# A change to a kernel

A Trainium2 kernel in raw Bass. Each change is traced through the code before it is run; then its result is given, and at the end why.

## The inputs

From the reference program:

~~~python
D_MODEL = 1024
BATCH = 1
SEQ = 512
DEPTH = 1
DEC_BATCH = 8
DEC_SEQ = 8
PAST_LEN = 1024
PAGE_SIZE = 128
GLA_HEADS = 4
GLA_DK = 64
GLA_DV = 128
GLA_GATE_RANK = 16
GLA_TAU = 16.0
GLA_CHUNK = 64
NSA_HEADS = 8
NSA_KV_HEADS = 2
NSA_GROUP = NSA_HEADS // NSA_KV_HEADS
NSA_HD = 64
CMP_LEN = 32
CMP_STRIDE = 16
SEL_BLOCK = 64
N_SEL = 8
WINDOW = 512
NSA_QBLOCK = 128
N_EXPERTS = 32
TOP_K = 4
D_EXPERT = 1024
SWIGLU_LIMIT = 7.0
SWIGLU_ALPHA = 1.702
MOE_BLOCK = 128
RMS_EPS = 1e-6
NEG_INF = -1e30
FORCE_SCORE = 1e4
GLA_QK_WIDTH = GLA_HEADS * GLA_DK
GLA_WIDTH = GLA_HEADS * GLA_DV
NSA_WIDTH = NSA_HEADS * NSA_HD
NSA_KV_WIDTH = 2 * NSA_KV_HEADS * NSA_HD
IN_SPLITS = (GLA_QK_WIDTH, GLA_QK_WIDTH, GLA_WIDTH, GLA_WIDTH, GLA_GATE_RANK,
             NSA_WIDTH, NSA_KV_WIDTH, NSA_KV_WIDTH, NSA_KV_WIDTH, 3 * NSA_HEADS)
D_IN = sum(IN_SPLITS)
MIX_WIDTH = GLA_WIDTH + NSA_WIDTH
kernel_name = "hymba_gla_nsa_moe_adaln_step"
~~~

## The kernel

This version passes the check below. Parts that the changes do not touch are left out, as marked.

~~~python
from contextlib import ExitStack
import numpy as np
import concourse.bass as bass
from concourse import mybir
F32 = mybir.dt.float32
F32R = mybir.dt.float32r
BF16 = mybir.dt.bfloat16
I32 = mybir.dt.int32
U32 = mybir.dt.uint32
ALU = mybir.AluOpType
ACT = mybir.ActivationFunctionType
AX = mybir.AxisListType
P = 128
D = 1024
KT = D // P
SEQ = 512
NSEQ, TS = 8, 8
NTOK = SEQ + NSEQ * TS
TILES = [(t * P, P) for t in range(SEQ // P)] + [(SEQ, NSEQ * TS)]
NT = len(TILES)
ST = NT - 1
PAST, PAGE = 1024, 128
GH, DK, DV, GRANK, CHUNK = 4, 64, 128, 16, 64
KVH, GRP, HD = 2, 4, 64
# ... lines 25 to 29 left out
NEG = -1e30
# ... lines 31 to 33 left out
C_KC, C_KS, C_KW = C_NQ + 512, C_NQ + 768, C_NQ + 1024
# ... lines 35 to 38 left out
GAPS = 16
NCMP_P = SEQ // GAPS - 1
NCMP_S = PAST // GAPS - 1
NBLK_S = PAST // 64
# ... lines 43 to 90 left out
    def sem(self, name, carry=False):
        s = self.nc.alloc_semaphore(name=name)
        (self.carried if carry else self.sems).append(s)
        return s
# ... lines 95 to 100 left out
    def take(self, words):
        at = self.top
        self.top += (words + 7) // 8 * 8
        return self.arena[:, at:at + words]
    def const(self, name):
        at, n = CONST_COLS[name]
        return self.consts[:, at:at + n]
class Stack:
    def __init__(self, core, at, end, tensor=None):
        self.tensor, self.at, self.end = core.arena if tensor is None else tensor, at, end
    def take(self, words):
        at = self.at
        self.at += (words + 7) // 8 * 8
        assert self.at <= self.end, (self.at, self.end)
        return self.tensor[:, at:at + words]
def linker(engine, sem):
    count = [0]
    def link(ins):
        count[0] += 1
        ins.then_inc(sem, 1)
        engine.wait_ge(sem, count[0])
    return link
def bcast(ap, dim, n):
    shape = list(ap.shape)
    return ap.unsqueeze(dim).to_broadcast(shape[:dim] + [n] + shape[dim:])
def project(core):
    nc, io, ps = core.nc, core.io, core.psum
    mod, proj, x, consts = core.mod, core.proj, core.x, core.consts
    ident = core.const("ident")
    own = Stack(core, core.z0, ARENA)
    CH = KT * CW
    landing, low, high = (core.named(name, own.at + at * CH, n * CH)
                          for name, at, n in (("w_in_landing", 0, 3), ("w_in_low", 0, 3), ("w_in_high", 3, 2)))
# ... lines 134 to 160 left out
    C_PS, ADA, XT = 0, 1, 4
# ... lines 162 to 164 left out
    s_win = [core.sem(f"win_in{i}") for i in range(3)]
# ... lines 166 to 173 left out
    core.s_const = s_const
    core.mod_d = nc.dram_tensor("modulation", [9, 6 * D], F32).ap()
# ... lines 176 to 396 left out
QN, KSF, KWF, GQF, GKF, GAF, NF = 0, 4, 5, 6, 8, 10, 11
def gla(core):
    nc, io, ps = core.nc, core.io, core.psum
    proj, feat, mix = core.proj, core.feat, core.mix
    ident = core.const("ident")
    own = Stack(core, core.z0, core.z1)
# ... lines 403 to 413 left out
    ss = own.take(NSEQ * 2 * DV).rearrange("p (b j v) -> p b j v", b=NSEQ, j=2)
# ... lines 415 to 422 left out
    s_zero, s_ft, s_fa, s_fd = (core.sem(n) for n in ("gla_zeroed", "feat_ps", "feat_by_act", "feat_by_dve"))
# ... lines 424 to 429 left out
    core.s_kvout = core.sem("kv_stored")
    core.n_kvout = 0
# ... lines 432 to 688 left out
    own = Stack(core, 0, core.z_consts)
    core.phi = own.take(2 * GAPS * P).rearrange("p (c l n) -> p c l n", c=2, l=GAPS)
    early = own.take(SLOTS // 2 * 512).rearrange("p (u n) -> p u n", u=SLOTS // 2)
    core.pages = [early[:, i, :] for i in range(SLOTS // 2)]
    core.pe_in = own.take(P)
    core.page_no = own.take(64).bitcast(I32)
    core.s_phi, core.s_pageno = (core.sem(n, carry=True) for n in ("phi_in", "page_numbers_in"))
    core.s_page = [[core.sem(f"page_in{i}_{u}", carry=True) for u in range(2)] for i in range(SLOTS)]
# ... lines 697 to 700 left out
    cache = core.io["cache_cmp"].rearrange("a n t c h d -> (a n) t (c h d)")
    eng.dma_start(core.pages[i % SLOTS][:, 256 * u:256 * u + 256],
                  cache[bass.ds(page, 1), :, :].rearrange("n t c -> (n t) c")).then_inc(core.s_page[i % SLOTS][u], 16)
def compress(core):
    nc, io, ps = core.nc, core.io, core.psum
    proj, ident = core.proj, core.const("ident")
    own = Stack(core, core.z0, core.z1)
    NB = NCMP_S
    core.kc = own.take((NSEQ + 1) * NB).rearrange("p (s n) -> p s n", n=NB)
    core.vc = own.take((NSEQ + 1) * P).rearrange("p (s n) -> p s n", n=P)
    kc, vc = core.kc, core.vc
    core.z_att = own.at
    phi, pe_in = core.phi, core.pe_in
    late = own.take(SLOTS // 2 * 512).rearrange("p (u n) -> p u n", u=SLOTS // 2)
    core.pages = pages = core.pages + [late[:, i, :] for i in range(SLOTS // 2)]
# ... lines 716 to 722 left out
    ROUNDS = ([("prompt", c) for c in range(2)] + [("pe", 0)] + [("tile", i) for i in range(NTILE // 2)]
              + [("tile", i) for i in range(NTILE // 2, NTILE // 2 + 4)] + [("v", 0), ("v", NSEQ)]
              + [("tile", i) for i in range(NTILE // 2 + 4, NTILE)] + [("v", HALF)])
    number = {x: n for n, x in enumerate(ROUNDS)}
    FIRST = number[("tile", NTILE // 2)]
    LAST = number[("v", HALF)]
    s_tr, s_tra, s_trd = (core.sem(n) for n in ("rounds_ps", "rounds_by_act", "rounds_by_dve"))
# ... lines 730 to 733 left out
        kind, i = ROUNDS[n]
        src = ps[:, n % 4, :]
# ... lines 736 to 750 left out
    with nc.Block() as block:
# ... lines 752 to 767 left out
            def turn(n):
                kind, i = ROUNDS[n]
                if n >= 4:
                    evacuated(pe, n - 4)
                out = ps[:, n % 4, :]
                if kind == "prompt":
                    for t in range(ST):
                        last = pe.transpose(out[:, t * P:(t + 1) * P], proj[:, t, C_KC + i * P:C_KC + (i + 1) * P], ident)
                elif kind == "pe":
                    pe.wait_ge(core.s_phi, 160)
                    last = pe.transpose(out[:, 0:2 * CL], pe_in[0:2 * CL, :], ident[0:2 * CL, 0:2 * CL])
                elif kind == "tile":
                    for u in range(2):
                        pe.wait_ge(core.s_page[i % SLOTS][u], 16 * (i // SLOTS + 1))
                        for c in range(2):
                            last = pe.transpose(out[:, c * 256 + u * P:c * 256 + (u + 1) * P],
                                                pages[i % SLOTS][:, 256 * u + c * P:256 * u + (c + 1) * P], ident)
                else:
                    pe.wait_ge(s_vt, {0: 1, NSEQ: 2, HALF: 3}[i])
                    seqs, nb = (1, NCMP_P) if i == NSEQ else (HALF, NCMP_S)
                    for s in range(seqs):
                        last = pe.transpose(out[0:nb, s * P:(s + 1) * P], vT[:, i + s, 0:nb], ident)
                last.then_inc(s_tr, 1)
# ... lines 791 to 812 left out
        def _(act):
            def copy(o, s):
                return act.activation(o, s, ACT.Copy)
            def move_half(half):
                n = subs(half)
                for g in range(4):
# ... lines 819 to 823 left out
                    act.activation(part[to, c, 0:n], ps[of, 4 + g, 0:n], ACT.Copy).then_inc(s_part, 1)
            def finish(half):
                for c, dst in enumerate((kc, vT)):
                    act.wait_ge(s_whole, 4 * half + 2 * c + 2)
# ... lines 828 to 832 left out
                    act.activation(out, blocks, ACT.Identity, bias=pe_bias).then_inc(s_vt if c else s_kc, 1)
                    if half == 0:
                        act.activation(dst[:, NSEQ, 0:NCMP_P], whole[:, 0, c, SUB_P:SUB_P + NCMP_P], ACT.Identity,
                                       bias=pe_bias).then_inc(s_vt if c else s_kc, 1)
            for n in range(0, FIRST, 2):
                evacuate(act, n, copy).then_inc(s_tra, 1)
            move_half(0)
            finish(0)
            for n in range(FIRST + FIRST % 2, LAST, 2):
                evacuate(act, n, copy).then_inc(s_tra, 1)
            move_half(1)
            finish(1)
            if LAST % 2 == 0:
                evacuate(act, LAST, copy).then_inc(s_tra, 1)
        @block.vector
        def _(dve):
            def add_halves(half):
                n = subs(half)
                for g in range(4):
                    c, h = divmod(g, 2)
                    dve.wait_ge(s_part, 4 * half + g + 1)
                    rows = slice(64 * h, 64 * h + 64)
                    dve.tensor_tensor(whole[rows, half, c, 0:n - 1], ps[rows, 4 + g, h:n - 1 + h],
                                      part[rows, c, 1 - h:n - h], ALU.add).then_inc(s_whole, 1)
# ... lines 857 to 859 left out
            for n in range(FIRST + 1 - FIRST % 2, LAST, 2):
                evacuate(dve, n, dve.tensor_copy).then_inc(s_trd, 1)
            add_halves(1)
# ... lines 863 to 868 stand in the diff
    core.table = top.take(64).bitcast(I32)
# ... lines 870 to 886 stand in the diff
    past_buffers(core)
    own = Stack(core, core.z_att, core.z_past)
    core.gates = own.take(NT * 24).rearrange("p (t n) -> p t n", t=NT)
    core.identb = own.take(P // 2).bitcast(BF16)
    core.maskb = own.take((P + 256 + 8 + 8 * NCMP_P) // 2).bitcast(BF16)
    core.z_samp = own.at
    gates, identb, maskb = core.gates, core.identb, core.maskb
    identx, causalx = own.take(P // 2).bitcast(BF16), own.take(P // 2).bitcast(BF16)
    kzc = own.take(KVH * NCMP_P)
    pp = own.take(2 * 2 * KVH * SEQ).rearrange("p (u b h n) -> p u b h n", u=2, b=2, h=KVH)
    pc = own.take(2 * KVH * NCMP_P).rearrange("p (u h n) -> p u h n", u=2, h=KVH)
    pT = own.take(2 * KVH * SEQ).rearrange("p (b h n) -> p b h n", b=2, h=KVH)
    pTc = own.take(KVH * P).rearrange("p (h n) -> p h n", h=KVH)
    oT = own.take(3 * P).rearrange("p (b n) -> p b n", b=3)
    mx = own.take(2 * 6).rearrange("p (u n) -> p u n", u=2)
    su = own.take(2 * 6).rearrange("p (u n) -> p u n", u=2)
    co = own.take(2 * 6).rearrange("p (u n) -> p u n", u=2)
    tmp = own.take(6 * HD).rearrange("p (b n) -> p b n", b=6)
    NU = (SEQ // P) * GRP
    SC = HD ** -0.5
    NR = 5
    BACK, TURN, OUT, CMP = 4, 5, 7, 3 * P
    s_zero, s_prep, s_ge = core.sem("prompt_kzc_zeroed"), core.sem("prompt_prep"), core.sem("gates_exp")
    s_scc, s_sc = core.sem("prompt_cmp_scores"), [core.sem("prompt_sel_scores"), core.sem("prompt_win_scores")]
    s_mc, s_m = core.sem("prompt_cmp_max"), [core.sem("prompt_sel_max"), core.sem("prompt_win_max")]
# ... lines 912 to 917 left out
    def moved(eng, k):
        u, r = divmod(k, NR)
        if r % 2 == 0:
            eng.wait_ge(s_pta, 3 * u + r // 2 + 1)
        else:
            eng.wait_ge(s_ptd, 2 * u + r // 2 + 1)
    def move(eng, u, r, copy):
        k = NR * u + r
        eng.wait_ge(s_pt, k + 1)
        if r == 0:
            return copy(pTc[0:NCMP_P], ps[0:NCMP_P, TURN + k % 2, 0:KVH * P].rearrange("p (h n) -> p h n", h=KVH))
        b, h = divmod(r - 1, KVH)
        return copy(pT[:, b, h, 0:keys_of(u)], ps[:, TURN + k % 2, 0:keys_of(u)])
    with nc.Block() as block:
        @block.gpsimd
        def _(pool):
            for h in range(KVH):
# ... lines 935 to 949 stand in the diff
                return act.activation(o, s, ACT.Copy)
            act.activation(gates[:, 0:ST, :], proj[:, 0:ST, C_NG:C_NG + 24], ACT.Exp, scale=-1.0)
            act.activation(gates[0:64, ST, :], proj[0:64, ST, C_NG:C_NG + 24], ACT.Exp, scale=-1.0).then_inc(s_ge, 1)
            def exp_cmp(u):
                act.wait_ge(s_mc, u + 1)
                for h in range(KVH):
                    last = act.activation(pc[:, u % 2, h, :], ps[:, BACK, CMP + h * NCMP_P:CMP + (h + 1) * NCMP_P], ACT.Exp,
                                          scale=SC, bias=mx[:, u % 2, h:h + 1], accum_out=su[:, u % 2, h:h + 1])
                last.then_inc(s_pc, 1)
            def exps(u, b):
                nk = keys_of(u)
                act.wait_ge(s_m[b], u + 1)
                for h in range(KVH):
                    i = 2 + 2 * b + h
                    last = act.activation(pp[:, u % 2, b, h, 0:nk], ps[:, 2 * b + h, 0:nk], ACT.Exp, scale=SC,
                                          bias=mx[:, u % 2, i:i + 1], accum_out=su[:, u % 2, i:i + 1])
                last.then_inc(s_p[b], 1)
            def copy_out(u):
                act.wait_ge(s_o, u + 1)
                copy(oT, ps[:, OUT, 0:3 * P].rearrange("p (b n) -> p b n", b=3)).then_inc(s_oc, 1)
            exp_cmp(0)
            exps(0, 0)
            for u in range(NU):
# ... lines 973 to 975 left out
                move(act, u, 0, copy).then_inc(s_pta, 1)
# ... lines 977 to 979 left out
                for r in (2, 4):
                    move(act, u, r, copy).then_inc(s_pta, 1)
            copy_out(NU - 1)
        @block.vector
        def _(dve):
            link = linker(dve, s_dve)
            dve.wait_ge(s_zero, 2)
# ... lines 987 to 1000 left out
            def negated(m):
                return dve.tensor_scalar(m, m, -SC, BIG, ALU.mult, ALU.min)
# ... lines 1003 to 1054 left out
        def _(pe):
# ... lines 1056 to 1098 left out
            def values(u):
                if u >= 1:
                    pe.wait_ge(s_oc, u)
                nb = u // GRP + 1
                moved(pe, NR * u)
                for h in range(KVH):
                    pe.matmul(ps[64 * h:64 * h + 64, OUT, 0:P], vc[0:NCMP_P, NSEQ, h * HD:(h + 1) * HD], pTc[0:NCMP_P, h, :],
                              start=True, stop=True)
                for b in range(2):
                    moved(pe, NR * u + 2 * b + 1)
                    moved(pe, NR * u + 2 * b + 2)
                    c0 = (C_KS, C_KW)[b] + P
                    for kb in range(nb):
                        for h in range(KVH):
                            last = pe.matmul(ps[64 * h:64 * h + 64, OUT, (1 + b) * P:(2 + b) * P],
                                             proj[:, kb, c0 + h * HD:c0 + (h + 1) * HD], pT[:, b, h, kb * P:(kb + 1) * P],
                                             start=(kb == 0), stop=(kb == nb - 1))
                last.then_inc(s_o, 1)
            def back(u):
                pe.wait_ge(s_oc, u + 1)
                pe.wait_ge(s_pc, min(u + 3, NU))
# ... lines 1120 to 1128 left out
            for u in range(NU):
                if u + 1 < NU:
                    scores(u + 1, 0)
                for r in range(NR):
                    to_key_major(u, r)
                    if r == 1 and u + 1 < NU:
                        score_cmp(u + 1)
                if u + 1 < NU:
# ... lines 1137 to 1139 left out
                values(u)
            back(NU - 1)
def sample_attention(core):
    nc, io, ps = core.nc, core.io, core.psum
# ... lines 1144 to 1176 stand in the diff
    s_dve = core.sem("dve_p5")
    def evacuate(eng, n, copy):
        kind, i, r = rounds[n]
        src = ps[:, T0 + n % 3, :]
        eng.wait_ge(s_tr, n + 1)
        if kind == "p":
            rows = 64 if r == 2 else P
            nb = 3 if r == 2 else 4
# ... lines 1185 to 1192 stand in the diff
        @block.sync
        def _(sp):
            sp.dma_start(gate_d, gates[0:R, ST, :]).then_inc(s_gd, 16)
            sp.wait_ge(s_gd, 16)
# ... lines 1197 to 1204 stand in the diff
            sp.dma_start(mix[0:R, ST, 512:1024].rearrange("p (q d) -> p q d", d=HD),
                         nsa_d.rearrange("h g b t d -> (b t) (h g) d")).then_inc(s_back, 16)
            sp.wait_ge(s_back, 16)
        @block.gpsimd
        def _(pool):
# ... lines 1210 to 1255 stand in the diff
                for g in range(GRP):
# ... lines 1257 to 1312 stand in the diff
                if n >= 3:
                    m = n - 3
                    pe.wait_ge(s_ea if by_act(m) else s_ed, sum(by_act(x) == by_act(m) for x in range(m + 1)))
# ... lines 1316 to 1358 stand in the diff
                        pe.wait_ge(s_es, i + 1)
                        pe.wait_ge(s_ew, i + 1)
# ... lines 1361 to 1400 stand in the diff
    own = Stack(core, core.pf, core.z1)
    core.gate2 = own.take(2 * D).rearrange("p (w n) -> p w n", w=2)
    core.blocks = own.take(NSLOT + 5).bitcast(I32)
    core.z_moe = own.at
    mixT = own.take(KT * NTOK).rearrange("p (k n) -> p k n", k=KT)
    wout = own.take(KT * D).rearrange("p (k n) -> p k n", k=KT)
    gate2 = core.gate2
    slot = own.take(NT * TOPK).bitcast(I32).rearrange("p (t j) -> p t j", t=NT)
# ... lines 1409 to 1412 left out
    gffn, br, junk = own.take(D), own.take(NE), own.take(D)
# ... lines 1414 to 1417 left out
    v8 = own.take(NT * 8).rearrange("p (t e) -> p t e", t=NT)
# ... lines 1419 to 1435 left out
    core.h2_d = nc.dram_tensor("h2_rows", [NTOK + BLK, D], F32).ap()
    core.ffn_d = nc.dram_tensor("ffn_rows", [NTOK + BLK, D], F32).ap()
    core.slot_d = nc.dram_tensor("slot_rows", [NSLOT * BLK, 2], I32).ap()
    core.bias_d = nc.dram_tensor("bias_parts", [NE, 3, 3 * D], BF16).ap()
    (s_w, s_wo, s_b, s_rt, s_exp, s_exps, s_exd, s_mt, s_mta, s_mtd, s_yp, s_res, s_rs, s_h, s_hd, s_hd1, s_htp, s_ht, s_lp,
     s_lg, s_nv, s_ew, s_ohr, s_rk, s_cnt, s_slot, s_blk, s_fill, s_bp, s_bo, s_wb, s_tok, s_zero, s_zo) = (core.sem(n) for n in (
         "g_ffn_in", "w_out_in", "biases_in", "router_in", "prompt_mod_in", "sample_mod_in", "scales_ready", "mixT_ps",
         "mixT_by_act", "mixT_by_dve", "y_ps", "residual", "rstd2_ready", "h2_ready", "h2_out0", "h2_out1", "h2T_ps",
         "h2T_ready", "logits_ps", "logits_ready", "neg_max", "weights_exp", "chosen", "ranks_ps", "ranks_read",
         "slots_ready", "blocks_ready", "filler_ready", "bias_parts", "bias_out", "bf16_consts", "fillers_out", "zero_ready", "zeros_out"))
# ... lines 1446 to 1448 left out
    core.w, core.mats, core.s_w = expert_weights(core)
    with nc.Block() as block:
        @block.sync
        def _(sp):
            sp.dma_start(wout, io["w_out"].rearrange("a (p k) n -> (a p) k n", k=KT)).then_inc(s_wo, 16)
            for t, (t0, n) in enumerate(TILES):
                src = io["x_prompt"][0, t0:t0 + n, :] if t < ST else io["x_sample"].rearrange("b t d -> (b t) d")
# ... lines 1456 to 1590 left out
            dve.tensor_copy(beforeb, core.const("before"))
# ... lines 1592 to 1673 left out
    core.moe = Stack(core, 0, words, core.named("expert_buffers", core.z_moe, words))
# ... lines 1675 to 1683 left out
    nc, ps = core.nc, core.psum
# ... lines 1685 to 1690 left out
    own = core.moe
    ident, one = own.take(P), own.take(1)
    w, s_w = core.w, core.s_w
    bias = own.take(2 * 512 // 2).bitcast(BF16).rearrange("p (m n) -> p m n", m=2)
# ... lines 1695 to 1717 left out
        number = j if prev is None else first_of(prev) + j
        return w[:, quarter % LANDING], quarter, number
    def used_blocks(eng, n=4):
# ... lines 1721 to 1848 left out
            def turn(src, sem):
                v = src.rearrange("s (p k) -> s k p", k=KT)
                for kt in range(KT):
                    last = pe.transpose(ps[:, TB + kt // 4, (kt % 4) * P:(kt % 4 + 1) * P], v[:, kt, :], ident)
                last.then_inc(sem, 1)
# ... lines 1854 to 2018 left out
    own = Stack(core, core.z_moe, ARENA)
# ... lines 2020 to 2077 left out
        core = Core(nc, ctx, io)
        core.x = core.take(NT * D).rearrange("p (t d) -> p t d", t=NT)
        core.mod = core.take(3 * 512).rearrange("p (b n) -> p b n", b=3)
        core.z_consts = core.top
        core.consts = core.take(N_CONST_A + N_CONST_B)
        core.pf = core.top
        core.proj_flat = core.take(NT * DIN)
        core.proj = core.proj_flat.rearrange("p (t n) -> p t n", t=NT)
        core.z0, core.z1 = core.top, core.top + ZONE
        mixed = Stack(core, core.z1, ARENA)
        core.mix = mixed.take(NT * D).rearrange("p (t d) -> p t d", t=NT)
        core.feat = mixed.take(NF * NTOK).rearrange("p (i n) -> p i n", i=NF)
# ... lines 2090 to 2092 left out
def kernel(**inputs):
# ... lines 2094 to 2097 left out
    for name in INPUTS:
        a = np.ascontiguousarray(inputs[name])
        arrays["in_" + name] = a
        io[name] = nc.dram_tensor("in_" + name, a.shape, mybir.dt.from_np(a.dtype), kind="ExternalInput").ap()
    arrays["consts"] = CONST_ARRAY
    io["consts"] = nc.dram_tensor("consts", CONST_ARRAY.shape, F32, kind="ExternalInput").ap()
    for i, shape in enumerate(OUTPUTS):
        io[f"out_{i}"] = nc.dram_tensor(f"out_{i}", shape, F32, kind="ExternalOutput").ap()
# ... lines 2106 to 2108 left out
~~~

## The check

Each version is built for the chip and then run in the instruction-level simulator with its race detector on. The run must end, and the outputs must be finite and agree with the reference within bounds. A version can fail by a data race, a semaphore race, a deadlock, NaN or inf, wrong values, a read of memory that it has not written, or a refusal by the build. The simulator fills memory that was never written with NaN and refuses most reads of bytes that still belong to an earlier tile. The race detector takes semaphore waits and drains, with what follows from them, as order. Queue order serves between TensorE's matmuls and transposes, except in the row-tile case below; on another engine it does not order a compute instruction's write after an earlier compute instruction's read, whatever the distance. It also counts as data races, when nothing orders them, two engines on one PSUM bank and 32-partition quadrant, reads included; two matmuls from different row tiles of one tiling mode into one bank and quadrant; and two Pool instructions in which different Q7 cores both read or both write the same 16 partitions, the cores being counted from each operand's start partition. A wait on an engine's compute instruction covers its earlier compute instructions. Most reads of SBUF or PSUM bytes last written under another tensor's name are refused, padding included.

## Change 1, to the kernel above

~~~diff
--- before.py
+++ after.py
@@ -863,6 +863,7 @@
             if LAST % 2 == 1:
                 evacuate(dve, LAST, dve.tensor_copy).then_inc(s_trd, 1)
 BIG = 1e28
+HELD = 6
 def past_buffers(core):
     core.z_past = core.z1 - 4 * PAST // PAGE * 256 - 64
     top = Stack(core, core.z_past, core.z1)
@@ -870,17 +871,27 @@
     core.sel = top.take(4 * PAST // PAGE * 256).rearrange("p (u k n) -> p u k n", u=4, k=PAST // PAGE)
     core.win = core.proj[:, 0:ST, 0:SEQ // P * 256].rearrange("p u (k n) -> p u k n", k=SEQ // P)
     core.s_table = core.sem("table2_in", carry=True)
-    core.s_sel = [core.sem(f"sel_in{i}", carry=True) for i in range(4)]
-    core.s_win = [core.sem(f"old_win_in{i}", carry=True) for i in range(4)]
+    more = core.feat.rearrange("p i n -> p (i n)")[:, GQF * NTOK:GQF * NTOK + 2 * SEQ // P * 256]
+    core.more_win = more.rearrange("p (u k n) -> p u k n", u=2, k=SEQ // P)
+    core.s_sel = [core.sem(f"sel_in{i}", carry=True) for i in range(HELD)]
+    core.s_win = [core.sem(f"old_win_in{i}", carry=True) for i in range(HELD)]
+def past_page(core, b, k):
+    b %= HELD
+    if b < 4:
+        return core.sel[:, b, k, :]
+    return core.proj[:, 2 * (b - 4) + k // 4, 1024 + 256 * (k % 4):1024 + 256 * (k % 4) + 256]
+def past_window(core, b):
+    b %= HELD
+    return core.win[:, b] if b < 4 else core.more_win[:, b - 4]
 def load_past(core, eng, b):
     cache = core.io["cache_sel"].rearrange("a n t c h d -> (a n) t (c h d)")
     old_win = core.io["state_win"].rearrange("a b (k p) c h d -> (a b) p k (c h d)", p=P)
     for k in range(PAST // PAGE):
         at = b * PAST // PAGE + k
         page = eng.value_load(core.table[0:1, at:at + 1], min_val=0, max_val=cache.shape[0] - 1)
-        eng.dma_start(core.sel[:, b % 4, k, :], cache[bass.ds(page, 1), :, :].rearrange("n t c -> (n t) c")
-                      ).then_inc(core.s_sel[b % 4], 16)
-    eng.dma_start(core.win[:, b % 4, :, :], old_win[b]).then_inc(core.s_win[b % 4], 16)
+        eng.dma_start(past_page(core, b, k), cache[bass.ds(page, 1), :, :].rearrange("n t c -> (n t) c")
+                      ).then_inc(core.s_sel[b % HELD], 16)
+    eng.dma_start(past_window(core, b), old_win[b]).then_inc(core.s_win[b % HELD], 16)
 def prompt_attention(core):
     nc, io, ps = core.nc, core.io, core.psum
     proj, feat, mix, ident, kc, vc = core.proj, core.feat, core.mix, core.const("ident"), core.kc, core.vc
@@ -935,15 +946,15 @@
                 rows = slice(64 * (1 - h), 64 * (1 - h) + 64)
                 pool.memset(kzc[rows, h * NCMP_P:(h + 1) * NCMP_P], 0.0).then_inc(s_zero, 1)
             pool.wait_ge(core.s_table, 16)
-            load_past(core, pool, 1)
-            load_past(core, pool, 3)
+            for b in range(1, HELD, 2):
+                load_past(core, pool, b)
         @block.sync
         def _(sp):
             sp.dma_start(core.table[0:1, 0:NSEQ * PAST // PAGE],
                          core.io["page_table"].rearrange("b n -> (b n)").unsqueeze(0)).then_inc(core.s_table, 16)
             sp.wait_ge(core.s_table, 16)
-            load_past(core, sp, 0)
-            load_past(core, sp, 2)
+            for b in range(0, HELD, 2):
+                load_past(core, sp, b)
         @block.scalar
         def _(act):
             def copy(o, s):
@@ -1144,33 +1155,41 @@
     proj, feat, mix, ident, kc, vc = core.proj, core.feat, core.mix, core.const("ident"), core.kc, core.vc
     gates, identb, maskb = core.gates, core.identb, core.maskb
     own = Stack(core, core.z_samp, core.z1 - 4 * PAST // PAGE * 256 - 64)
-    sel, win, s_vin, s_win = core.sel, core.win, core.s_sel, core.s_win
+    low = Stack(core, 0, core.z_consts)
+    s_vin, s_win = core.s_sel, core.s_win
     NP, R = PAST // PAGE, NSEQ * TS
     NWT = SEQ // P
     NKS, NKW = PAST + R, SEQ + R
+    NU, SC = NSEQ // 2, HD ** -0.5
     qs = own.take(NSEQ * 64).rearrange("p (b n) -> p b n", b=NSEQ)
-    grow = own.take(NSEQ // 2 * 3).rearrange("p (i b) -> p i b", b=3)
-    kTs = own.take(2 * PAST).rearrange("p (s n) -> p s n", s=2)
-    kTw = own.take(2 * SEQ).rearrange("p (s n) -> p s n", s=2)
-    ss, ws, pc = own.take(NKS), own.take(NKW), own.take(64)
+    grow = own.take(NU * 3).rearrange("p (i b) -> p i b", b=3)
+    kTs = [stack.take(2 * PAST).rearrange("p (s n) -> p s n", s=2) for stack in (own, low)]
+    kTw = [stack.take(2 * SEQ).rearrange("p (s n) -> p s n", s=2) for stack in (own, low)]
+    ss = [low.take(NKS) for _ in range(2)]
+    ws = [low.take(NKW) for _ in range(2)]
+    fresh = own.take(NU * 2 * R).rearrange("p (i b n) -> p i b n", i=NU, b=2)
+    pc = own.take(NU * 64).rearrange("p (i n) -> p i n", i=NU)
     pT = own.take(16 * P).rearrange("p (k n) -> p k n", k=16)
-    im, sc, sc2, v8, bm = own.take(16), own.take(16), own.take(16), own.take(8), own.take(16)
-    mx, su, co = own.take(3), own.take(3), own.take(3)
+    im, sc, sc2, bm = (own.take(NU * 16).rearrange("p (i n) -> p i n", i=NU) for _ in range(4))
+    v8 = own.take(NU * 8).rearrange("p (i n) -> p i n", i=NU)
+    mxc, suc, coc = (own.take(NU) for _ in range(3))
+    mx, su, co = (own.take(NU * 2).rearrange("p (i b) -> p i b", b=2) for _ in range(3))
     res = own.take(2 * P).rearrange("p (u n) -> p u n", u=2)
     nsa_d = nc.dram_tensor("nsa_rows", [KVH, GRP, NSEQ, TS, HD], F32).ap()
     gate_d = nc.dram_tensor("gate_rows", [R, 24], F32).ap()
-    NU, SC = NSEQ // 2, HD ** -0.5
-    A, C, W, O, T0 = 0, 2, 3, 4, 5
-    rounds = [("k", 0, r) for r in range(6)]
+    A, W, O, F, T0 = 0, 2, 3, 4, 5
+    CMP, IMP = 0, 3 * P
+    rounds = [("k", 0, r) for r in range(6)] + [("k", 1, r) for r in range(6)]
     for i in range(NU):
-        if i + 1 < NU:
-            rounds += [("k", i + 1, r) for r in range(6)]
         rounds += [("p", i, r) for r in range(4)]
+        if i + 2 < NU:
+            rounds += [("k", i + 2, r) for r in range(6)]
     number = {x: n for n, x in enumerate(rounds)}
     s_zero, s_q, s_gd, s_gr = (core.sem(n) for n in ("qs_zeroed", "qs_ready", "gates_out", "gate_rows_in"))
     s_tr, s_ea, s_ed = core.sem("tr_ps"), core.sem("tr_by_act"), core.sem("tr_by_dve")
-    s_sc, s_cc, s_wc, s_mc, s_ec = (core.sem(n) for n in ("scores_ps", "small_copied", "win_copied", "cmp_max", "cmp_exp"))
-    s_im, s_imp, s_pn = core.sem("imp_rows"), core.sem("imp_ps"), core.sem("cmp_normed")
+    s_cs, s_mc, s_ec, s_fs, s_fc = (core.sem(n) for n in ("cmp_scores", "cmp_max", "cmp_exp", "fresh_scores", "fresh_copied"))
+    s_im, s_imp = core.sem("imp_rows"), core.sem("imp_ps")
+    s_sc, s_wc, s_taken = core.sem("scores_ps"), core.sem("win_copied"), core.sem("scores_masked")
     s_ms, s_mw, s_es, s_ew = (core.sem(n) for n in ("sel_max", "win_max", "sel_exp", "win_exp"))
     s_pv, s_res, s_back = (core.sem(n) for n in ("pv_ps", "res_ready", "nsa_in"))
     s_rout = [core.sem(f"res_out{u}") for u in range(2)]
@@ -1185,8 +1204,8 @@
             return copy(pT[0:rows, 4 * r:4 * r + nb, :], src[0:rows, 0:nb * P].rearrange("p (k n) -> p k n", n=P))
         s, q = divmod(r, 3)
         if q < 2:
-            return copy(kTs[:, s, q * 512:(q + 1) * 512], src)
-        return copy(kTw[:, s, :], src)
+            return copy(kTs[i % 2][:, s, q * 512:(q + 1) * 512], src)
+        return copy(kTw[i % 2][:, s, :], src)
     def by_act(n):
         return n % 2 == 0
     with nc.Block() as block:
@@ -1197,8 +1216,8 @@
             for b in range(NSEQ):
                 sp.dma_start(grow[64 * (b % 2):64 * (b % 2) + 64, b // 2, :],
                              gate_d[TS * b:TS * b + TS, :].rearrange("t (q b) -> q t b", b=3)).then_inc(s_gr, 16)
-            for b in range(4, NSEQ, 2):
-                sp.wait_ge(s_pv, (b - 4) // 2 + 1)
+            for b in range(HELD, NSEQ, 2):
+                sp.wait_ge(s_pv, (b - HELD) // 2 + 1)
                 load_past(core, sp, b)
             for u in range(2):
                 sp.wait_ge(s_rout[u], 64 * NU // 2)
@@ -1210,46 +1229,81 @@
             pool.memset(qs, 0.0).then_inc(s_zero, 1)
             pool.memset(pc, 0.0).then_inc(s_zero, 1)
             for i in range(NU):
+                if 2 * i + HELD + 1 < NSEQ:
+                    pool.wait_ge(s_pv, i + 1)
+                    load_past(core, pool, 2 * i + HELD + 1)
                 pool.wait_ge(s_res, i + 1)
                 for s in range(2):
                     for h in range(KVH):
                         pool.dma_start(nsa_d[h, :, 2 * i + s, :, :],
                                        res[64 * s + 32 * h:64 * s + 32 * h + 32, i % 2, h * HD:(h + 1) * HD]
                                        ).then_inc(s_rout[i % 2], 16)
-                if 2 * i + 5 < NSEQ:
-                    pool.wait_ge(s_pv, i + 1)
-                    load_past(core, pool, 2 * i + 5)
         @block.scalar
         def _(act):
             def copy(o, s):
                 return act.activation(o, s, ACT.Copy)
-            def turn(ns):
-                for n in ns:
+            def turn(kind, i):
+                for r in range(6 if kind == "k" else 4):
+                    n = number[(kind, i, r)]
                     if by_act(n):
                         evacuate(act, n, copy).then_inc(s_ea, 1)
-            turn(range(6))
+            def window(i):
+                act.wait_ge(s_sc, i + 1)
+                if i >= 2:
+                    act.wait_ge(s_tr, number[("p", i - 2, 3)] + 1)
+                copy(ws[i % 2][:, 0:SEQ], ps[:, W, :]).then_inc(s_wc, 1)
+            def exps(i):
+                act.wait_ge(s_mw, i + 1)
+                w, s = ws[i % 2], ss[i % 2]
+                act.activation(w, w, ACT.Exp, scale=SC, bias=mx[:, i, 1:2], accum_out=su[:, i, 1:2]).then_inc(s_ew, 1)
+                act.wait_ge(s_ms, i + 1)
+                act.activation(s, s, ACT.Exp, scale=SC, bias=mx[:, i, 0:1], accum_out=su[:, i, 0:1]).then_inc(s_es, 1)
+            act.wait_ge(s_fs, 1)
+            copy(fresh, ps[:, F, :].rearrange("p (i b n) -> p i b n", i=NU, b=2)).then_inc(s_fc, 1)
+            act.wait_ge(s_mc, 1)
+            act.wait_ge(s_zero, 2)
             for i in range(NU):
-                act.wait_ge(s_sc, i + 1)
-                if i > 0:
-                    act.wait_ge(s_tr, number[("p", i - 1, 3)] + 1)
-                act.activation(ws[:, 0:SEQ], ps[:, W, :], ACT.Copy).then_inc(s_wc, 1)
-                act.wait_ge(s_mc, i + 1)
-                act.activation(pc[:, 0:NCMP_S], pc[:, 0:NCMP_S], ACT.Exp, scale=SC, bias=mx[:, 0:1],
-                               accum_out=su[:, 0:1]).then_inc(s_ec, 1)
-                act.wait_ge(s_mw, i + 1)
-                act.activation(ws, ws, ACT.Exp, scale=SC, bias=mx[:, 2:3], accum_out=su[:, 2:3]).then_inc(s_ew, 1)
-                act.wait_ge(s_ms, i + 1)
-                act.activation(ss, ss, ACT.Exp, scale=SC, bias=mx[:, 1:2], accum_out=su[:, 1:2]).then_inc(s_es, 1)
+                last = act.activation(pc[:, i, 0:NCMP_S], ps[:, O, CMP + i * NCMP_S:CMP + (i + 1) * NCMP_S], ACT.Exp, scale=SC,
+                                      bias=mxc[:, i:i + 1], accum_out=suc[:, i:i + 1])
+            last.then_inc(s_ec, 1)
+            turn("k", 0)
+            window(0)
+            turn("k", 1)
+            exps(0)
+            for i in range(NU):
                 if i + 1 < NU:
-                    turn(number[("k", i + 1, r)] for r in range(6))
-                turn(number[("p", i, r)] for r in range(4))
+                    window(i + 1)
+                turn("p", i)
+                if i + 1 < NU:
+                    exps(i + 1)
+                if i + 2 < NU:
+                    turn("k", i + 2)
         @block.vector
         def _(dve):
             link = linker(dve, s_dve)
-            def turn(ns):
-                for n in ns:
+            def turn(kind, i):
+                for r in range(6 if kind == "k" else 4):
+                    n = number[(kind, i, r)]
                     if not by_act(n):
                         evacuate(dve, n, dve.tensor_copy).then_inc(s_ed, 1)
+            def negated(m):
+                return dve.tensor_scalar(m, m, -SC, BIG, ALU.mult, ALU.min)
+            def masked(i):
+                s, w = ss[i % 2], ws[i % 2]
+                dve.wait_ge(s_sc, i + 1)
+                if i >= 2:
+                    dve.wait_ge(s_tr, number[("p", i - 2, 3)] + 1)
+                dve.tensor_copy(s[:, PAST:NKS], fresh[:, i, 0, :])
+                link(dve.tensor_copy(w[:, SEQ:NKW], fresh[:, i, 1, :]))
+                dve.wait_ge(s_wc, i + 1)
+                link(dve.tensor_reduce(mx[:, i, 1:2], w, AX.X, ALU.max))
+                negated(mx[:, i, 1:2]).then_inc(s_mw, 1)
+                dve.tensor_tensor(s[:, 0:PAST].rearrange("p (k n) -> p k n", k=NBLK_S),
+                                  ps[:, A:A + 2, :].rearrange("p a n -> p (a n)").rearrange("p (k n) -> p k n", k=NBLK_S),
+                                  bcast(bm[:, i, :], 2, 64), ALU.add).then_inc(s_taken, 1)
+                dve.wait_ge(s_taken, i + 1)
+                link(dve.tensor_reduce(mx[:, i, 0:1], s, AX.X, ALU.max))
+                negated(mx[:, i, 0:1]).then_inc(s_ms, 1)
             dve.wait_ge(s_zero, 2)
             for h in range(KVH):
                 rows = slice(64 * h, 64 * h + 64)
@@ -1257,56 +1311,52 @@
                     last = dve.tensor_copy(qs[rows, :, 32 * h + 8 * g:32 * h + 8 * g + 8],
                                            feat[rows, QN + g, SEQ:NTOK].rearrange("p (b t) -> p b t", t=TS))
             last.then_inc(s_q, 1)
-            turn(range(6))
+            dve.wait_ge(s_cs, 1)
+            link(dve.tensor_reduce(mxc, ps[:, O, CMP:CMP + NU * NCMP_S].rearrange("p (i n) -> p i n", i=NU), AX.X, ALU.max))
+            negated(mxc).then_inc(s_mc, 1)
+            turn("k", 0)
+            dve.wait_ge(s_ec, 1)
+            link(dve.tensor_scalar(coc, suc, 1e-30, None, ALU.max))
+            link(dve.reciprocal(coc, coc))
+            link(dve.tensor_tensor(pc[:, :, 0:NCMP_S], pc[:, :, 0:NCMP_S], bcast(coc, 2, NCMP_S), ALU.mult))
+            link(dve.tensor_reduce(im, pc.rearrange("p i (j n) -> p i j n", n=4), AX.X, ALU.add))
+            dve.tensor_tensor(im[:, :, 1:16], im[:, :, 1:16], pc[:, :, 3:63:4], ALU.add).then_inc(s_im, 1)
+            turn("k", 1)
+            dve.wait_ge(s_imp, 1)
+            link(dve.tensor_copy(sc, ps[:, O, IMP:IMP + NU * 16].rearrange("p (i n) -> p i n", i=NU)))
+            link(dve.memset(sc[:, :, 0:16:15], -1.0))
             for i in range(NU):
-                dve.wait_ge(s_sc, i + 1)
-                if i > 0:
-                    dve.wait_ge(s_tr, number[("p", i - 1, 3)] + 1)
-                link(dve.tensor_copy(pc[:, 0:NCMP_S], ps[:, C, 0:NCMP_S]))
-                dve.tensor_copy(ss[:, PAST:NKS], ps[:, C, 64:64 + R])
-                dve.tensor_copy(ws[:, SEQ:NKW], ps[:, C, 128:128 + R]).then_inc(s_cc, 1)
-                link(dve.tensor_reduce(mx[:, 0:1], pc[:, 0:NCMP_S], AX.X, ALU.max))
-                dve.tensor_scalar(mx[:, 0:1], mx[:, 0:1], -SC, BIG, ALU.mult, ALU.min).then_inc(s_mc, 1)
-                dve.wait_ge(s_cc, i + 1)
-                dve.wait_ge(s_wc, i + 1)
-                link(dve.tensor_reduce(mx[:, 2:3], ws, AX.X, ALU.max))
-                dve.tensor_scalar(mx[:, 2:3], mx[:, 2:3], -SC, BIG, ALU.mult, ALU.min).then_inc(s_mw, 1)
-                dve.wait_ge(s_ec, i + 1)
-                link(dve.tensor_scalar(co[:, 0:1], su[:, 0:1], 1e-30, None, ALU.max))
-                link(dve.reciprocal(co[:, 0:1], co[:, 0:1]))
-                link(dve.tensor_scalar(pc[:, 0:NCMP_S], pc[:, 0:NCMP_S], co[:, 0:1], None, ALU.mult))
-                link(dve.tensor_reduce(im, pc.rearrange("p (j n) -> p j n", n=4), AX.X, ALU.add))
-                dve.tensor_tensor(im[:, 1:16], im[:, 1:16], pc[:, 3:63:4], ALU.add).then_inc(s_im, 1)
-                dve.wait_ge(s_imp, i + 1)
-                link(dve.tensor_copy(sc, ps[:, O, 384:400]))
-                link(dve.memset(sc[:, 0:16:15], -1.0))
-                link(dve.max(v8, sc))
-                link(dve.memset(v8[:, 5:8], 3e38))
-                link(dve.match_replace(sc2, v8, sc, -2.0))
-                link(dve.tensor_scalar(bm, sc2, -2.0, None, ALU.is_equal))
-                link(dve.tensor_scalar(bm, bm, -1.0, -NEG, ALU.add, ALU.mult))
-                link(dve.memset(bm[:, 0:16:15], 0.0))
-                link(dve.tensor_tensor(ss[:, 0:PAST].rearrange("p (k n) -> p k n", k=NBLK_S),
-                                       ps[:, A:A + 2, :].rearrange("p a n -> p (a n)").rearrange("p (k n) -> p k n", k=NBLK_S),
-                                       bcast(bm, 2, 64), ALU.add))
-                link(dve.tensor_reduce(mx[:, 1:2], ss, AX.X, ALU.max))
-                dve.tensor_scalar(mx[:, 1:2], mx[:, 1:2], -SC, BIG, ALU.mult, ALU.min).then_inc(s_ms, 1)
+                last = dve.max(v8[:, i, :], sc[:, i, :])
+            link(last)
+            link(dve.memset(v8[:, :, 5:8], 3e38))
+            for i in range(NU):
+                last = dve.match_replace(sc2[:, i, :], v8[:, i, :], sc[:, i, :], -2.0)
+            link(last)
+            link(dve.tensor_scalar(bm, sc2, -2.0, None, ALU.is_equal))
+            link(dve.tensor_scalar(bm, bm, -1.0, -NEG, ALU.add, ALU.mult))
+            link(dve.memset(bm[:, :, 0:16:15], 0.0))
+            dve.wait_ge(s_fc, 1)
+            masked(0)
+            for i in range(NU):
                 if i + 1 < NU:
-                    turn(number[("k", i + 1, r)] for r in range(6))
-                turn(number[("p", i, r)] for r in range(4))
+                    masked(i + 1)
+                turn("p", i)
+                if i + 2 < NU:
+                    turn("k", i + 2)
                 dve.wait_ge(s_ew, i + 1)
                 dve.wait_ge(s_es, i + 1)
-                link(dve.tensor_scalar(co[:, 1:3], su[:, 1:3], 1e-30, None, ALU.max))
-                link(dve.reciprocal(co[:, 1:3], co[:, 1:3]))
+                c = co[:, i, :]
+                link(dve.tensor_scalar(c, su[:, i, :], 1e-30, None, ALU.max))
+                link(dve.reciprocal(c, c))
                 dve.wait_ge(s_gr, 16 * NSEQ)
-                link(dve.tensor_tensor(co[:, 1:3], co[:, 1:3], grow[:, i, 1:3], ALU.mult))
+                link(dve.tensor_tensor(c, c, grow[:, i, 1:3], ALU.mult))
                 dve.wait_ge(s_pv, i + 1)
                 if i >= 2:
                     dve.wait_ge(s_rout[i % 2], 64 * (i // 2))
                 r = res[:, i % 2, :]
                 link(dve.tensor_scalar(r, ps[:, O, 0:P], grow[:, i, 0:1], None, ALU.mult))
-                link(dve.scalar_tensor_tensor(r, ps[:, O, P:2 * P], co[:, 1:2], r, ALU.mult, ALU.add))
-                dve.scalar_tensor_tensor(r, ps[:, O, 2 * P:3 * P], co[:, 2:3], r, ALU.mult, ALU.add).then_inc(s_res, 1)
+                link(dve.scalar_tensor_tensor(r, ps[:, O, P:2 * P], c[:, 0:1], r, ALU.mult, ALU.add))
+                dve.scalar_tensor_tensor(r, ps[:, O, 2 * P:3 * P], c[:, 1:2], r, ALU.mult, ALU.add).then_inc(s_res, 1)
         @block.tensor
         def _(pe):
             def take_bank(n):
@@ -1316,43 +1366,35 @@
             def evacuated(n):
                 pe.wait_ge(s_ea, sum(by_act(x) for x in range(n + 1)))
                 pe.wait_ge(s_ed, sum(not by_act(x) for x in range(n + 1)))
+            def rows(i, s, bank, a, b, rhs, start, stop):
+                return pe.matmul(ps[64 * s:64 * s + 64, bank, a:b], qs[:, 2 * i + s, :], rhs, start=start, stop=stop)
             def keys(i):
                 for r in range(6):
                     n = number[("k", i, r)]
                     s, q = divmod(r, 3)
                     b = 2 * i + s
                     if q == 0:
-                        pe.wait_ge(s_vin[b % 4], 16 * NP * (b // 4 + 1))
+                        pe.wait_ge(s_vin[b % HELD], 16 * NP * (b // HELD + 1))
                     if q == 2:
-                        pe.wait_ge(s_win[b % 4], 16 * (b // 4 + 1))
+                        pe.wait_ge(s_win[b % HELD], 16 * (b // HELD + 1))
                     take_bank(n)
                     for k in range(4):
-                        src = sel[:, b % 4, 4 * q + k, 0:P] if q < 2 else win[:, b % 4, k, 0:P]
+                        src = past_page(core, b, 4 * q + k)[:, 0:P] if q < 2 else past_window(core, b)[:, k, 0:P]
                         last = pe.transpose(ps[:, T0 + n % 3, k * P:(k + 1) * P], src, ident)
                     last.then_inc(s_tr, 1)
             def scores(i):
                 evacuated(number[("k", i, 5)])
                 if i > 0:
-                    pe.wait_ge(s_ms, i)
-                    pe.wait_ge(s_mw, i)
-                nm = maskb[:, P + 64 * i:P + 64 * i + R]
-                old = maskb[:, P + 256:P + 256 + TS]
-                def rows(s, bank, a, b, rhs, stop):
-                    return pe.matmul(ps[64 * s:64 * s + 64, bank, a:b], qs[:, 2 * i + s, :], rhs, start=True, stop=stop)
+                    pe.wait_ge(s_taken, i)
+                    pe.wait_ge(s_wc, i)
                 for s in range(2):
-                    last = rows(s, C, 0, NCMP_S, kc[:, 2 * i + s, :], True)
-                for a, slot in ((64, KSF), (128, KWF)):
-                    for s in range(2):
-                        rows(s, C, a, a + R, feat[:, slot, SEQ:NTOK], False)
-                    pe.matmul(ps[:, C, a:a + R], identb, nm, start=False, stop=True)
-                for s in range(2):
-                    rows(s, W, 0, SEQ, kTw[:, s, :], False)
-                pe.matmul(ps[:, W, 0:TS], identb, old, start=False, stop=True)
+                    rows(i, s, W, 0, SEQ, kTw[i % 2][:, s, :], True, False)
+                pe.matmul(ps[:, W, 0:TS], identb, maskb[:, P + 256:P + 256 + TS], start=False, stop=True)
                 for half in range(2):
                     for s in range(2):
-                        last = rows(s, A + half, 0, 512, kTs[:, s, half * 512:(half + 1) * 512], True)
+                        last = rows(i, s, A + half, 0, 512, kTs[i % 2][:, s, half * 512:(half + 1) * 512], True, True)
                 last.then_inc(s_sc, 1)
-            def weights(i):
+            def turn_weights(i):
                 for r in range(4):
                     n = number[("p", i, r)]
                     if r == 0:
@@ -1361,40 +1403,56 @@
                     take_bank(n)
                     if r == 0 and i > 0:
                         pe.wait_ge(s_pv, i)
-                    srcs = {0: [ss[:, k * P:(k + 1) * P] for k in range(4)],
-                            1: [ss[:, k * P:(k + 1) * P] for k in range(4, 8)],
-                            2: [ss[:, PAST:NKS], ws[:, SEQ:NKW], pc],
-                            3: [ws[:, k * P:(k + 1) * P] for k in range(4)]}[r]
+                    s, w = ss[i % 2], ws[i % 2]
+                    srcs = {0: [s[:, k * P:(k + 1) * P] for k in range(4)],
+                            1: [s[:, k * P:(k + 1) * P] for k in range(4, 8)],
+                            2: [s[:, PAST:NKS], w[:, SEQ:NKW], pc[:, i, :]],
+                            3: [w[:, k * P:(k + 1) * P] for k in range(4)]}[r]
                     for k, src in enumerate(srcs):
                         last = pe.transpose(ps[0:src.shape[1], T0 + n % 3, k * P:(k + 1) * P], src, ident)
                     last.then_inc(s_tr, 1)
+            def values(i):
                 evacuated(number[("p", i, 3)])
                 if i > 0:
                     pe.wait_ge(s_res, i)
+                def group(br, terms):
+                    for k, (w, v) in enumerate(terms):
+                        for s in range(2):
+                            c = slice(64 * s, 64 * s + 64)
+                            last = pe.matmul(ps[c, O, br * P:(br + 1) * P], w[:, c], v[s], start=(k == 0),
+                                             stop=(k == len(terms) - 1))
+                    return last
+                two = range(2)
+                group(0, [(pT[0:NCMP_S, 10], [vc[0:NCMP_S, 2 * i + s, :] for s in two])])
+                group(1, [(pT[:, k], [past_page(core, 2 * i + s, k)[:, P:256] for s in two]) for k in range(NP)]
+                      + [(pT[0:64, 8], [proj[0:64, ST, C_KS + P:C_KS + 256] for s in two])])
+                group(2, [(pT[:, 12 + k], [past_window(core, 2 * i + s)[:, k, P:256] for s in two]) for k in range(NWT)]
+                      + [(pT[0:64, 9], [proj[0:64, ST, C_KW + P:C_KW + 256] for s in two])]).then_inc(s_pv, 1)
+            pe.wait_ge(s_q, 1)
+            for i in range(NU):
                 for s in range(2):
-                    b, c = 2 * i + s, slice(64 * s, 64 * s + 64)
-                    def group(br, terms):
-                        for k, (w, v) in enumerate(terms):
-                            last = pe.matmul(ps[c, O, br * P:(br + 1) * P], w, v, start=(k == 0), stop=(k == len(terms) - 1))
-                        return last
-                    group(0, [(pT[0:NCMP_S, 10, c], vc[0:NCMP_S, b, :])])
-                    group(1, [(pT[:, k, c], sel[:, b % 4, k, P:256]) for k in range(NP)]
-                          + [(pT[0:64, 8, c], proj[0:64, ST, C_KS + P:C_KS + 256])])
-                    last = group(2, [(pT[:, 12 + k, c], win[:, b % 4, k, P:256]) for k in range(NWT)]
-                                 + [(pT[0:64, 9, c], proj[0:64, ST, C_KW + P:C_KW + 256])])
-                last.then_inc(s_pv, 1)
-            pe.wait_ge(s_q, 1)
+                    last = rows(i, s, O, CMP + i * NCMP_S, CMP + (i + 1) * NCMP_S, kc[:, 2 * i + s, :], True, True)
+            last.then_inc(s_cs, 1)
+            for i in range(NU):
+                for b, slot in enumerate((KSF, KWF)):
+                    a = (2 * i + b) * R
+                    for s in range(2):
+                        rows(i, s, F, a, a + R, feat[:, slot, SEQ:NTOK], True, False)
+                    last = pe.matmul(ps[:, F, a:a + R], identb, maskb[:, P + 64 * i:P + 64 * i + R], start=False, stop=True)
+            last.then_inc(s_fs, 1)
             keys(0)
             scores(0)
+            keys(1)
+            pe.wait_ge(s_im, 1)
+            pe.matmul(ps[:, O, IMP:IMP + NU * 16], core.const("same_q"), im.rearrange("p i n -> p (i n)"), start=True, stop=True
+                      ).then_inc(s_imp, 1)
             for i in range(NU):
-                pe.wait_ge(s_im, i + 1)
-                if i > 0:
-                    pe.wait_ge(s_res, i)
-                pe.matmul(ps[:, O, 384:400], core.const("same_q"), im, start=True, stop=True).then_inc(s_imp, 1)
                 if i + 1 < NU:
-                    keys(i + 1)
                     scores(i + 1)
-                weights(i)
+                turn_weights(i)
+                if i + 2 < NU:
+                    keys(i + 2)
+                values(i)
 def output_and_router(core):
     nc, io, ps = core.nc, core.io, core.psum
     x, mix, ident = core.x, core.mix, core.const("ident")
~~~

### Trace

1. Hunks in diff order.
 - Past buffers: `HELD = 6`; samples with `b % 6` of 4 or 5 get pages in `core.proj[:, 2 * (b - 4) + k // 4, 1024 + ...]` and a window in `core.more_win` over `feat`; `s_sel`, `s_win` grow from 4 to 6.
 - Prompt loads: three samples on Pool (1, 3, 5) and three on SP (0, 2, 4).
 - Sample buffers: `low` over words 0..z_consts; double `kTs`, `kTw`, `ss`, `ws`; batched `pc`, `im`, `sc`, `bm`, `fresh`; banks A=0,1 W=2 O=3 F=4 T0=5..7; new `rounds` order; new semaphores `s_cs`, `s_fs`, `s_fc`, `s_taken`.
 - SP and Pool: reloads start at b=6.
 - ACT, DVE, PE: compressed scores for all pairs up front, scores of pair i+1 ahead of the weights of pair i.

2. Space. `low`: x is 5·1024 = 5120 words and mod 1536, so z_consts is 6656. `low` takes kTs 2048, kTw 1024, ss 2·1088, ws 2·576, total 6400, under 6656. `own` loses a 1088 and a 576 block and gains 512 for `fresh` and about 400 of small arrays, so it shrinks.

3. Is 0..6400 still alive? `own = Stack(core, 0, core.z_consts)` already put `phi`, pages and `pe_in` there for compress, so x was overwritten, and part of mod too: phi is 4096 words, and the remainder passes 5120 even at four slots. The later mod readers are among lines left out. Output has `prompt_mod_in` and `sample_mod_in` semaphores and reloads x sources from `io`, which fits mod being dead. Stack defaults to `core.arena`, as x and mod do, so the tensor name is the same.

4. Extra page slots. b=4 takes proj tiles 0 and 1, b=5 tiles 2 and 3, columns 1024..2047. By the input splits the GLA gate is 1024..1535, the rank 1536..1551, the queries 1552..2063, and C_KC is C_NQ + 512 = 2064 (C_NQ itself is left out). Printed prompt readers use C_KS+128 onward, C_KW and C_NG, all above. Queries are held in `feat` at QN=0..3, as the sample code reads them. Tile ST=4 is not touched. The key/value columns stored by `kv_stored` would start at 2064, beyond 2047.

5. `more_win`: starts at 6·576 = 3456 and takes 2·4·256 = 2048 words, to 5504, under 11·576 = 6336. KSF=4 and KWF=5 end at 3456 exactly. The overwritten slots are GQF, GKF, and GAF is at 5760, beyond. Both classes of GLA data had their phase in an earlier Block, as had the proj columns 0..1023 already reused by `win`.

6. Reload counts. b=6: SP waits `s_pv` ≥ (6-6)//2+1 = 1, then slot 0, whose semaphore goes 128 to 256; PE waits 16·8·(6//6+1) = 256. b=7: Pool at i=0, 7 < 8, waits `s_pv` 1; i=1 gives 9, none. `s_pv` 1 follows `values(0)`, the last reader of slots 0 and 1, and PE's keys(3) comes after values(0), so there is no cycle. b=4, b=5 use fresh slots at count 128.

7. Round numbering: k0 0-5, k1 6-11, p0 12-15, k2 16-21, p1 22-25, k3 26-31, p2 32-35, p3 36-39. PE issues keys(0), keys(1), then weights(0), keys(2), weights(1), keys(3), weights(2), weights(3): equal. ACT and DVE turns follow k0, k1, p0, k2, p1, k3, p2, p3: equal.

8. Can the start hang? DVE gives `s_q`; PE gives `s_cs`, then `s_fs`; ACT copies F, waits `s_mc`; DVE reduces O and gives `s_mc`; ACT exps and gives `s_ec`. keys(1) at n=10 needs round 7 by DVE, which comes after `s_im`, itself needing only `s_ec`. PE then meets `s_im`, and `s_imp` follows. DVE does masked(0) with `s_fc`, `s_sc` 1 and `s_wc` 1, all reachable.

9. Middle trip, i=1. scores(2) waits `s_taken` 2 and `s_wc` 2, from masked(1) and window(1), done before p0 was turned. weights(1) needs exps(1), which ACT runs after p0. keys(3) at n=29 needs round 26 by ACT, which comes after exps(2); that needs masked(2), which needs scores(2), issued earlier. Last trip: scores(3) was issued at i=2; i=3 has only weights and values. No cycle.

10. Bank O. CMP columns 0..251, IMP 384..447, values 0..383. DVE reads for the max, then ACT reads after `s_mc`; PE's IMP matmul waits `s_im`, downstream of `s_ec`, so both readers are finished. DVE copies IMP into `sc` before its p0 turn; values(0) waits `evacuated(15)`, and round 15 is odd, thus DVE, whose completion covers the copy. Later values wait `s_res`. Bank F has one writer phase and one ACT read after `s_fs`.

11. Banks A and W. DVE's `s_taken` is on the add that reads A; ACT's `s_wc` is on the copy from W; scores(i+1) waits both. T0 banks rotate by three with `take_bank`, as before.

12. Do interleaved s groups in `values` destroy sums? The Trainium skill's PSUM page says the first matmul's clear covers the bank times the quadrants written. s=0 writes quadrants 0,1 and s=1 writes 2,3; within one s the branch groups are sequential, so each finishes before the next clear. In F, both halves start, then the 128-row mask adds at the same columns, before the next pair of starts. Contraction rows always begin at partition 0.

13. Reuse of doubled buffers. masked(2) writes `ss[0]` after `s_tr` ≥ number(p,0,3)+1 = 16, so the transposes that read it are complete; ACT's window(2) waits the same. kTs[0] is rewritten by k2 evacuations, which wait on transposes queued after scores(0); the wait on a PE instruction covers its earlier ones. pT is rewritten only after PE's `s_pv` wait.

14. Same-engine DVE order, since the Trainium skill's VectorE page warns that the drain does not protect a read after a write. Fresh copies: linked. Max then `negated`: linked. The add into `s` is followed by `dve.wait_ge(s_taken, i + 1)`. `v8` and `sc2` loops link the last instruction, covering the earlier. `co`, `res` chains are linked.

15. Unwritten bytes: `pc` is fully zeroed by Pool and ACT waits `s_zero` 2 before its exps; column 63 stays zero, so the 4-way reduce is finite. `pc[:, :, 3:63:4]` has 15 entries matching 1:16. `ss` and `ws` are filled in both parts before the max. Row 63 of the pc transpose is evacuated but unused.

16. Weighing: shapes, counts and waits close on the printed lines. The riskiest new access is the early load into proj 1024..2047 during prompt attention, where some reader lines are left out; the queries' copy in `feat[rows, QN + g, ...]` and the column arithmetic close it as far as printed. The forecast is a pass.

Verdict before the run: it passes the check (chance of passing: 86 in 100).

### Result

The version passed the check.

## Why change 1 passed

A near version deadlocked:

~~~text
DeadlockException: Deadlock detected!
simulate(): machine quiescent with 11 timeline(s) still parked — deadlock:
  Core 0: PE waits for SP, SP waits for PE.
  The program has branches, so an instruction said to be still to come may never run.
  Core 0: PE is stuck at I-6805 (EventSemaphore, just before kernel.py:1372): sel_in0 (Sem134) is 128 and must be >= 256. SP I-5910 (DMACopy, kernel.py:881) would add 16, but comes 4 instructions after I-5898, where SP is stuck; 7 more instructions would add to it.
[cut]
~~~

From that version to this one (the hunks that bear on the fault; one other is left out):

~~~diff
--- before.py
+++ after.py
@@ -864,4 +864,5 @@
                 evacuate(dve, LAST, dve.tensor_copy).then_inc(s_trd, 1)
 BIG = 1e28
+HELD = 6
 def past_buffers(core):
     core.z_past = core.z1 - 4 * PAST // PAGE * 256 - 64
@@ -871,6 +872,16 @@
     core.win = core.proj[:, 0:ST, 0:SEQ // P * 256].rearrange("p u (k n) -> p u k n", k=SEQ // P)
     core.s_table = core.sem("table2_in", carry=True)
-    core.s_sel = [core.sem(f"sel_in{i}", carry=True) for i in range(4)]
-    core.s_win = [core.sem(f"old_win_in{i}", carry=True) for i in range(4)]
+    more = core.feat.rearrange("p i n -> p (i n)")[:, GQF * NTOK:GQF * NTOK + 2 * SEQ // P * 256]
+    core.more_win = more.rearrange("p (u k n) -> p u k n", u=2, k=SEQ // P)
+    core.s_sel = [core.sem(f"sel_in{i}", carry=True) for i in range(HELD)]
+    core.s_win = [core.sem(f"old_win_in{i}", carry=True) for i in range(HELD)]
+def past_page(core, b, k):
+    b %= HELD
+    if b < 4:
+        return core.sel[:, b, k, :]
+    return core.proj[:, 2 * (b - 4) + k // 4, 1024 + 256 * (k % 4):1024 + 256 * (k % 4) + 256]
+def past_window(core, b):
+    b %= HELD
+    return core.win[:, b] if b < 4 else core.more_win[:, b - 4]
 def load_past(core, eng, b):
     cache = core.io["cache_sel"].rearrange("a n t c h d -> (a n) t (c h d)")
@@ -879,7 +890,7 @@
         at = b * PAST // PAGE + k
         page = eng.value_load(core.table[0:1, at:at + 1], min_val=0, max_val=cache.shape[0] - 1)
-        eng.dma_start(core.sel[:, b % 4, k, :], cache[bass.ds(page, 1), :, :].rearrange("n t c -> (n t) c")
-                      ).then_inc(core.s_sel[b % 4], 16)
-    eng.dma_start(core.win[:, b % 4, :, :], old_win[b]).then_inc(core.s_win[b % 4], 16)
+        eng.dma_start(past_page(core, b, k), cache[bass.ds(page, 1), :, :].rearrange("n t c -> (n t) c")
+                      ).then_inc(core.s_sel[b % HELD], 16)
+    eng.dma_start(past_window(core, b), old_win[b]).then_inc(core.s_win[b % HELD], 16)
 def prompt_attention(core):
     nc, io, ps = core.nc, core.io, core.psum
@@ -936,6 +947,6 @@
                 pool.memset(kzc[rows, h * NCMP_P:(h + 1) * NCMP_P], 0.0).then_inc(s_zero, 1)
             pool.wait_ge(core.s_table, 16)
-            load_past(core, pool, 1)
-            load_past(core, pool, 3)
+            for b in range(1, HELD, 2):
+                load_past(core, pool, b)
         @block.sync
         def _(sp):
@@ -943,6 +954,6 @@
                          core.io["page_table"].rearrange("b n -> (b n)").unsqueeze(0)).then_inc(core.s_table, 16)
             sp.wait_ge(core.s_table, 16)
-            load_past(core, sp, 0)
-            load_past(core, sp, 2)
+            for b in range(0, HELD, 2):
+                load_past(core, sp, b)
         @block.scalar
         def _(act):
@@ -1206,6 +1217,6 @@
                 sp.dma_start(grow[64 * (b % 2):64 * (b % 2) + 64, b // 2, :],
                              gate_d[TS * b:TS * b + TS, :].rearrange("t (q b) -> q t b", b=3)).then_inc(s_gr, 16)
-            for b in range(4, NSEQ, 2):
-                sp.wait_ge(s_pv, (b - 4) // 2 + 1)
+            for b in range(HELD, NSEQ, 2):
+                sp.wait_ge(s_pv, (b - HELD) // 2 + 1)
                 load_past(core, sp, b)
             for u in range(2):
@@ -1219,7 +1230,7 @@
             pool.memset(pc, 0.0).then_inc(s_zero, 1)
             for i in range(NU):
-                if 2 * i + 5 < NSEQ:
+                if 2 * i + HELD + 1 < NSEQ:
                     pool.wait_ge(s_pv, i + 1)
-                    load_past(core, pool, 2 * i + 5)
+                    load_past(core, pool, 2 * i + HELD + 1)
                 pool.wait_ge(s_res, i + 1)
                 for s in range(2):
@@ -1364,10 +1375,10 @@
                     b = 2 * i + s
                     if q == 0:
-                        pe.wait_ge(s_vin[b % 4], 16 * NP * (b // 4 + 1))
+                        pe.wait_ge(s_vin[b % HELD], 16 * NP * (b // HELD + 1))
                     if q == 2:
-                        pe.wait_ge(s_win[b % 4], 16 * (b // 4 + 1))
+                        pe.wait_ge(s_win[b % HELD], 16 * (b // HELD + 1))
                     take_bank(n)
                     for k in range(4):
-                        src = sel[:, b % 4, 4 * q + k, 0:P] if q < 2 else win[:, b % 4, k, 0:P]
+                        src = past_page(core, b, 4 * q + k)[:, 0:P] if q < 2 else past_window(core, b)[:, k, 0:P]
                         last = pe.transpose(ps[:, T0 + n % 3, k * P:(k + 1) * P], src, ident)
                     last.then_inc(s_tr, 1)
@@ -1414,7 +1425,7 @@
                 two = range(2)
                 group(0, [(pT[0:NCMP_S, 10], [vc[0:NCMP_S, 2 * i + s, :] for s in two])])
-                group(1, [(pT[:, k], [sel[:, (2 * i + s) % 4, k, P:256] for s in two]) for k in range(NP)]
+                group(1, [(pT[:, k], [past_page(core, 2 * i + s, k)[:, P:256] for s in two]) for k in range(NP)]
                       + [(pT[0:64, 8], [proj[0:64, ST, C_KS + P:C_KS + 256] for s in two])])
-                group(2, [(pT[:, 12 + k], [win[:, (2 * i + s) % 4, k, P:256] for s in two]) for k in range(NWT)]
+                group(2, [(pT[:, 12 + k], [past_window(core, 2 * i + s)[:, k, P:256] for s in two]) for k in range(NWT)]
                       + [(pT[0:64, 9], [proj[0:64, ST, C_KW + P:C_KW + 256] for s in two])]).then_inc(s_pv, 1)
             pe.wait_ge(s_q, 1)
~~~

The easiest break is the reordered PE queue. Trips 0 and 1 issue `keys(i + 2)` before `values(i)`, but a sample whose slot is reused can only be reloaded after `s_pv`, which `values` raises.

With `HELD = 6`, `keys(2)` reads samples 4 and 5 from their own slots. `for b in range(0, HELD, 2)` on SP and `for b in range(1, HELD, 2)` on Pool loaded them during prompt attention, so PE needs only 16·8·1 = 128. Sample 6 reuses slot 0: SP waits `s_pv` ≥ 1, and PE needs 256 in `keys(3)`, which is queued after `values(0)`. Sample 7 does the same through Pool.

The near version used `b % 4`. There `keys(2)` waited 16·8·(4//4+1) = 256 on `sel_in0`, while SP held sample 4 back until `s_pv` ≥ 1 from `values(0)`, queued behind that wait. The message shows this: `sel_in0` is 128, and one SP load plus 7 more (8 pages) would still add to it.

In the passing kernel before the change, trip 0 ran `weights(0)`, which raised `s_pv`, before trip 1 issued `keys(2)`.

The rule comes from the code and the message: an in-order queue must not wait on what its own later instruction enables.

The trace in hindsight. Step 6 decided it: it recounted 256 for slot 0, 128 for samples 4 and 5, and placed `keys(3)` after `values(0)`. Steps 8 and 9 support the absence of a cycle.

Step 8 is false in "itself needing only `s_ec`": on DVE, `turn("k", 0)` also stands before `s_im`, so the transposes of rounds 1, 3 and 5 are needed as well. Those come from `keys(0)`, so no cycle follows.

Step 3 (mod and x being dead, the value of SLOTS) and parts of steps 4 and 5 (which code last reads proj 1024..2047 and the GLA slots of `feat`) rested on left-out lines. The pass settles these doubts in the simulator; it proves nothing about the chip.

To carry over. When a software pipeline moves a load's consumer ahead of the instruction that frees its slot, count the slots held against the samples needed, and check that every reload's release is queued on that engine before the wait for the reload.
